# A change to a kernel

A Trainium2 kernel in raw Bass. Each change is traced through the code before it is run; then its result is given, and at the end why.

## The inputs

From the reference program:

~~~python
D_MODEL = 2048
BATCH = 1
SEQ = 256
DEPTH = 2
PLE_DIM = 256
N_MIXERS = 2
RET_HEADS = 8
RET_QK_DIM = D_MODEL // RET_HEADS
RET_V_DIM = 2 * D_MODEL // RET_HEADS
RET_PROJ = 2 * RET_HEADS * RET_QK_DIM + 2 * RET_HEADS * RET_V_DIM
RET_CHUNK = 128
ROPE_BASE = 10000.0
POOL_WIDTH = 2 * D_MODEL
POOL_WINDOWS = (2, 4, 8, 16)
POOL_GROUPS = len(POOL_WINDOWS)
POOL_GROUP_DIM = POOL_WIDTH // POOL_GROUPS
N_RET_LAYERS = (DEPTH + 1) // 2
N_POOL_LAYERS = DEPTH // 2
NORM_EPS = 1e-6
GN_EPS = 1e-5
kernel_name = "retnet_pool_interleaved_hybrid"
_drawn_inputs = setup_inputs
def setup_inputs(seed: int = 0) -> dict:
    key = jax.random.key(seed)
    ks = jax.random.split(key, 16)
    nrm = jax.random.normal
    f32 = jnp.float32
    x = nrm(ks[0], (BATCH, SEQ, D_MODEL), f32)
    p = nrm(ks[1], (DEPTH, BATCH, SEQ, PLE_DIM), f32)
    ret_norm = 1.0 + 0.02 * nrm(ks[2], (N_RET_LAYERS, D_MODEL), f32)
    ret_w_in = nrm(ks[3], (N_RET_LAYERS, D_MODEL, RET_PROJ), f32) * D_MODEL ** -0.5
    ret_w_out = nrm(ks[4], (N_RET_LAYERS, RET_HEADS * RET_V_DIM, D_MODEL), f32) * (RET_HEADS * RET_V_DIM) ** -0.5
    pool_norm = 1.0 + 0.02 * nrm(ks[5], (N_POOL_LAYERS, D_MODEL), f32)
    pool_w_in = nrm(ks[6], (N_POOL_LAYERS, D_MODEL, 2 * POOL_WIDTH), f32) * D_MODEL ** -0.5
    pool_w_group = nrm(ks[7], (N_POOL_LAYERS, POOL_GROUPS, POOL_GROUP_DIM, POOL_GROUP_DIM), f32) * POOL_GROUP_DIM ** -0.5
    pool_scale = 1.0 + 0.1 * nrm(ks[8], (N_POOL_LAYERS, POOL_WIDTH), f32)
    pool_w_out = nrm(ks[9], (N_POOL_LAYERS, POOL_WIDTH, D_MODEL), f32) * POOL_WIDTH ** -0.5
    ple_norm = 1.0 + 0.02 * nrm(ks[10], (DEPTH, D_MODEL), f32)
    ple_w_gate = nrm(ks[11], (DEPTH, D_MODEL, D_MODEL), f32) * D_MODEL ** -0.5
    ple_w_proj = nrm(ks[12], (DEPTH, PLE_DIM, D_MODEL), f32) * PLE_DIM ** -0.5
    final_norm = 1.0 + 0.02 * nrm(ks[13], (D_MODEL,), f32)
    return {"x": x, "p": p, "ret_norm": ret_norm, "ret_w_in": ret_w_in, "ret_w_out": ret_w_out,
            "pool_norm": pool_norm, "pool_w_in": pool_w_in, "pool_w_group": pool_w_group,
            "pool_scale": pool_scale, "pool_w_out": pool_w_out, "ple_norm": ple_norm,
            "ple_w_gate": ple_w_gate, "ple_w_proj": ple_w_proj, "final_norm": final_norm}
def setup_inputs(seed=0):
    import zlib
    import numpy as np
    out = dict(_drawn_inputs(seed))
    spreads = {}
    factors = {'ret_norm': 2.847, 'pool_norm': 5.36, 'ple_norm': 50.847, 'final_norm': 7.686}
    for name, (base, spread) in spreads.items():
        noise = np.random.default_rng([zlib.crc32(name.encode()), seed]).standard_normal(out[name].shape)
        drawn = base * np.exp(spread * noise) if base else spread * noise
        out[name] = __import__('jax').numpy.asarray(drawn.astype(out[name].dtype))
    for name, factor in factors.items():
        out[name] = (out[name] * factor).astype(out[name].dtype)
    return out
~~~

## The kernel

This version passes the check below. Parts that the changes do not touch are left out, as marked.

~~~python
from contextlib import ExitStack
import concourse.bass as bass
from concourse import mybir
F32 = mybir.dt.float32
F32R = mybir.dt.float32r
I32 = mybir.dt.int32
U16 = mybir.dt.uint16
ALU = mybir.AluOpType
ACT = mybir.ActivationFunctionType
AX = mybir.AxisListType
P = 128
D = 2048
TT = 2
SEQ = TT * P
COL = 512
NC = D // COL
KD = D // P
HEADS = 8
DK = D // HEADS
WINDOWS = (2, 4, 8, 16)
GROUPS = len(WINDOWS)
GDIM = 2 * D // GROUPS
KG = GDIM // P
# ... lines 24 to 26 left out
UNIT = 2
# ... lines 28 to 30 left out
KD_U = KD // UNIT
RO_U = COL // P // UNIT
PO_U = KG // UNIT
HEAD_U = 3 * KD_U + NC * RO_U
GROUP_U = 4 * KD_U + 2 * PO_U + NC * PO_U
EMB_U = NC
GATE_U = NC * KD_U
RET0 = 0
RET1 = 3 * KD_U
CLOSE_A = RET1 + (HEADS - 1) * HEAD_U
POOL0 = CLOSE_A + EMB_U + NC * RO_U + GATE_U
POOL1 = POOL0 + 4 * KD_U + 2 * PO_U
CLOSE_B = POOL1 + (GROUPS - 1) * GROUP_U
UNITS = CLOSE_B + EMB_U + NC * PO_U + GATE_U
PIECES = UNITS * UNIT // PIECE
STAGES = 5
MAGIC = 0x5F3759DF
NEWTON = 3
LAST = ((0, 0, COL, "C"), (1, 0, COL, "C"))
RS_STEPS = 3 + 3 * NEWTON
HEAD_STEPS = 3 + RS_STEPS
O_RET = (HEADS - 2) * NC
WARM = 18
PAD = WINDOWS[-1] // 2
WINDOW_STEPS = 5
U_FIRST = (KD_U + 3, 2 * KD_U + 3)
U_LATER = (2 * KD_U - 2, 3 * KD_U - 2)
# ... lines 58 to 71 stand in the diff
    def __init__(self, eng, sem):
        self.eng, self.sem, self.n, self.base = eng, sem, 0, 0
    def mark(self, ins):
        ins.then_inc(self.sem, 1)
        self.n += 1
    def wait(self):
        self.eng.wait_ge(self.sem, self.base + self.n)
def trunk(nc, stream, first0, first1, x, xT, pT, gains, pool_scale, final_gain, rope, decay, wider, counts, ident, out):
    with ExitStack() as ctx:
        def sb(name, shape, dt):
            return ctx.enter_context(nc.sbuf_tensor(name, shape, dt))
        def sem(name):
            return ctx.enter_context(nc.semaphore(name))
        idn = sb("idn", [P, P], F32)
        gain = sb("gain", [P, STAGES - 1, KD], F32)
        pscale = sb("pscale", [P, GROUPS * KG], F32)
# ... lines 88 to 99 left out
        sb("line_pad", [P, (-nc.sbuf_base % LINE) // 32 * 8], F32)
        w_raw = sb("w_raw", [P, RAW, PIECE * COL], F32)
        w_hi = sb("w_hi", [P, RING, UNIT * COL], F32R)
        w_lo = sb("w_lo", [P, RING, UNIT * COL], F32R)
        xa_hi = sb("xa_hi", [P, KD, SEQ], F32R)
        xa_lo = sb("xa_lo", [P, KD, SEQ], F32R)
        oT0 = nc.sbuf_base
        oT_hi = sb("oT_hi", [P, KG, SEQ], F32R)
        oT_lo = sb("oT_lo", [P, KG, SEQ], F32R)
        h = sb("h", [P, TT, D], F32)
        emb0 = nc.sbuf_base
        emb = sb("emb", [P, TT, D], F32)
        def turn_buffers(name, a, b, c):
            return (nc.alloc_sbuf_tensor_at("halves" + name, [P, TT, 2, COL], U16, offset=a),
                    nc.alloc_sbuf_tensor_at("halvesT" + name, [P, 2 * COL // P, SEQ], U16, offset=b),
                    nc.alloc_sbuf_tensor_at("words" + name, [P, COL // P, SEQ], F32, offset=c))
        in_emb = turn_buffers("_e", emb0, emb0 + 4096, emb0 + 8192)
# ... lines 117 to 122 stand in the diff
        arena0 = nc.sbuf_base
        assert arena0 % LINE == 0
        sb("arena", [P, ARENA_KB * 256], F32)
        def at(name, kb, shape, dt):
            return nc.alloc_sbuf_tensor_at(name, shape, dt, offset=arena0 + kb * 1024)
        ropec = at("ropec", 0, [P, TT, DK], F32)
        ropes = at("ropes", 4, [P, TT, DK], F32)
        dec = at("dec", 8, [P, HEADS, SEQ], F32)
        qk = at("qk", 16, [P, TT, COL], F32)
        qk2 = at("qk2", 20, [P, TT, COL], F32)
        pr = at("pr", 20, [P, SEQ + P], F32)
        pr_hi = at("pr_hi", 22, [P, SEQ + P], F32R)
# ... lines 135 to 139 left out
        first = nc.alloc_sbuf_tensor_at("first", [P, KD + UNIT * (SEQ + COL)], F32, offset=emb0 + 8192)
# ... lines 141 to 146 left out
        pr_lo = at("pr_lo", 44, [P, SEQ + P], F32R)
        xb_hi = at("xb_hi", 0, [P, KD, SEQ], F32R)
        xb_lo = at("xb_lo", 16, [P, KD, SEQ], F32R)
        u = at("u", 0, [P, TT, COL], F32)
        uT = at("uT", 4, [P, 4, SEQ], F32)
        dT_hi = at("dT_hi", 8, [P, KG, SEQ], F32R)
        dT_lo = at("dT_lo", 16, [P, KG, SEQ], F32R)
        gm = at("gm", 24, [P, 2, TT, COL], F32)
        sums = [nc.alloc_sbuf_tensor_at(f"sums{i}", [P, 4, PAD + SEQ], F32,
                                        offset=arena0 + 32 * 1024 + i * 4 * (PAD + SEQ) * 4) for i in range(2)]
        d_tmp = sums[0][:, :, PAD:]
        wide = at("wide", 43, [P, GROUPS * (GROUPS - 1)], F32)
# ... lines 159 to 165 stand in the diff
        first_landed = [sem(f"first_landed{b}") for b in range(UNIT)]
        xT_landed = [sem(f"xT_landed{c}") for c in range(NC)]
        first_hi = sem("first_hi")
        first_lo = sem("first_lo")
        x0_hi = sem("x0_hi")
        x0_ready = sem("x0_ready")
        zero_ready = sem("zero_ready")
        gain_landed = sem("gain_landed")
        x_landed = [sem(f"x_landed{c}") for c in range(NC)]
        p_landed = sem("p_landed")
        rope_landed = sem("rope_landed")
        dec_landed = sem("dec_landed")
# ... lines 178 to 189 left out
        xT_ready = sem("xT_ready")
# ... lines 191 to 198 left out
        halves_ready = sem("halves_ready")
        halvesT_landed = sem("halvesT_landed")
# ... lines 201 to 217 left out
        h_ready = sem("h_ready")
# ... lines 219 to 221 left out
        d_ready = sem("d_ready")
        psig_ready = sem("psig_ready")
        pg_ready = sem("pg_ready")
        m_ready = sem("m_ready")
        mT_done = sem("mT_done")
        mT_hi = sem("mT_hi")
        mT_ready = sem("mT_ready")
        fin_ready = sem("fin_ready")
        out_v = sem("out_v")
        out_a = sem("out_a")
        tile_done = sem("tile_done")
        z_tile = sem("z_tile")
        ssq_tile = sem("ssq_tile")
        rs_tile = sem("rs_tile")
        fin_tile = sem("fin_tile")
        h_tile = sem("h_tile")
        dve_step = sem("dve_step")
        block = ctx.enter_context(nc.Block())
        @block.sync
        def _(sp):
            def x_chunk(c):
                sp.dma_start(h[:, :, c * COL:(c + 1) * COL],
                             x[:, c * COL:(c + 1) * COL].rearrange("(t p) d -> p t d", p=P)).then_inc(x_landed[c], 16)
            def piece(s):
                sp.dma_start(w_raw[:, s, :], stream[s, :, :]).then_inc(w_landed[s], 16)
            sp.dma_start(first[:, 0:KD + SEQ + COL], first0).then_inc(first_landed[0], 16)
            sp.dma_start(w_raw[:, 0, UNIT * COL:], stream[0, :, UNIT * COL:]).then_inc(w_landed[0], 16)
            def xT_part(c):
                cols = x_cols(4 * c, 4 * c + 4)
                sp.dma_start(xT_raw[:, cols], xT[:, cols]).then_inc(xT_landed[c], 16)
# ... lines 252 to 256 left out
            xT_part(1)
            x_chunk(0)
            piece(2)
            x_chunk(1)
            piece(3)
            xT_part(2)
            x_chunk(2)
            next_round(1, 0)
            x_chunk(3)
            xT_part(3)
            next_round(1, 1)
            sp.dma_start(ropec[:], rope[0]).then_inc(rope_landed, 16)
            sp.dma_start(ropes[:], rope[1]).then_inc(rope_landed, 16)
            next_round(1, 2)
            next_round(1, 3)
            def transpose_halves(bufs):
                for t in range(TT):
                    sp.dma_start_transpose(bufs[1][:, :, t * P:(t + 1) * P],
                                           bufs[0][:, t, :, :].rearrange("p two n -> p (two n)")).then_inc(halvesT_landed, 16)
            def pieces(u0, u1, loop, n, turns, bufs):
                for q in range(u0 // 2, u1 // 2):
                    for j, u in enumerate(turns):
                        if u == 2 * q - u0:
                            sp.wait_ge(halves_ready, n + (2 * j + 2))
                            sp.sem_inc(turn_begun, 1)
                            transpose_halves(bufs[j])
                    next_round(loop + q // RAW, q % RAW)
# ... lines 284 to 296 stand in the diff
            sp.wait_ge(out_v, 3)
            sp.wait_ge(out_a, 3)
            sp.dma_start(out[P:, 0:2 * COL], emb[:, 1, 0:2 * COL]).then_inc(stored, 16)
            sp.wait_ge(out_v, 4)
            sp.dma_start(out[P:, 3 * COL:], emb[:, 1, 3 * COL:]).then_inc(stored, 16)
            sp.wait_ge(stored, 4 * 16)
        @block.gpsimd
        def _(pool):
            pool.wait_ge(xT_landed[NC - 1], 16)
            pool.dma_start(idn[:], ident).then_inc(idn_landed, 16)
            pool.dma_start(gain[:], gains).then_inc(gain_landed, 16)
            pool.dma_start(pscale[:], pool_scale).then_inc(pscale_landed, 16)
# ... lines 309 to 317 left out
        def _(pe):
# ... lines 319 to 326 left out
                    mm = pe.matmul(acc[pair][t][:, 0:n], xl, wh, start=False, stop=last and b == UNIT - 1)
                return mm
            def unit(u, base, pair, hi, lo, k0, first, last, seg=0):
                pe.wait_ge(lo_ready, base + (u + 1))
                for t in range(TT):
                    mm = products(t, (seg + u) % RING, pair, hi, lo, k0, first, last)
                mm.then_inc(unit_used, 1)
            def transpose4(src, tiles):
                for j in range(4):
                    for t in range(TT):
                        mm = pe.transpose(side[j // 2][:, (j % 2) * SEQ + t * P:(j % 2) * SEQ + (t + 1) * P],
                                          src(t)[:, tiles + j * P:tiles + (j + 1) * P], idn[:])
# ... lines 339 to 350 stand in the diff
                transpose4(lambda t: yn[:, t, :], 0).then_inc(yT_done, 1)
            def qk_transposes(hd):
                pe.wait_ge(qk_ready, hd + 1)
                transpose4(lambda t: qk[:, t, :], 0).then_inc(qkT_done, 1)
            def scores(hd):
                pe.wait_ge(qkT_ready, hd + 1)
                for keys, queries, o in ((slice(0, P), slice(0, SEQ), 0), (slice(P, SEQ), slice(P, SEQ), SEQ)):
                    for j in range(2):
                        st = side[0][:, o:o + queries.stop - queries.start]
                        kh, kl = qkT_hi[:, 2 + j, keys], qkT_lo[:, 2 + j, keys]
                        qh, ql = qkT_hi[:, j, queries], qkT_lo[:, j, queries]
                        pe.matmul(st, kh, qh, start=j == 0, stop=False)
# ... lines 363 to 390 left out
            def first_head():
                first_units()
                for u, (pair, k) in enumerate(FIRST):
# ... lines 394 to 435 left out
            def group(g, base, first, seg):
                o = 0 if first else NC * PO_U
# ... lines 438 to 440 left out
                for k in range(KD_U):
                    if first and k % 2 == 0:
                        pe.wait_ge(xT_ready, NC + k // 2 + 1)
                    unit(k, base, "A", xa_hi, xa_lo, k * UNIT, k == 0, k == KD_U - 1, seg)
                    if first and k == 1:
                        h_transposes(2, NC - 1)
# ... lines 447 to 452 left out
                if not first:
                    pe.wait_ge(m_ready, n2)
                    pe.wait_ge(mT_ready, n2)
                    for c in range(NC):
# ... lines 457 to 462 left out
                        for k in range(PO_U):
                            unit(2 * KD_U + c * PO_U + k, base, "BACB"[c], oT_hi, oT_lo, k * UNIT, k == 0,
                                 k == PO_U - 1, seg)
# ... lines 466 to 479 left out
                for k in range(PO_U):
                    unit(4 * KD_U + o + k, base, "A", dT_hi, dT_lo, k * UNIT, k == 0, k == PO_U - 1, seg)
                if not first:
                    pe.wait_ge(o_read, g * NC + (O_RET + NC))
                for k in range(PO_U):
                    unit(4 * KD_U + PO_U + o + k, base, "B", dT_hi, dT_lo, k * UNIT, k == 0, k == PO_U - 1, seg)
            def close(layer, base, seg, ou):
                for c in range(EMB_U):
# ... lines 488 to 513 left out
                last = EMB_U + NC * ou + GATE_U
                if layer == 1:
                    last -= RING
                for u in range(EMB_U, last):
                    c, k = divmod(u - EMB_U, ou)
                    z, kz = divmod(u - EMB_U - NC * ou, KD_U)
                    if c < NC:
                        if k == 0 and c in (1, 2):
                            pe.wait_ge(e_read, z0 + c + 2)
                        if k == 0 and c == 3:
                            pe.wait_ge(h_ready, h0 + 1)
                        unit(u, base, "BACB"[c], oT_hi, oT_lo, k * UNIT, k == 0, k == ou - 1, seg)
                    else:
                        if kz == 0 and z < 3:
                            pe.wait_ge(h_ready, h0 + z + 2)
                        if kz == 0 and z == 3:
                            pe.wait_ge(z_read, z0 + 2)
                        if z == 0 and kz % 2 == 0:
                            pe.wait_ge(xT_ready, NC * (2 * layer) + kz // 2 + 1)
                        unit(u, base, "ACBC"[z], xb_hi, xb_lo, kz * UNIT, kz == 0, kz == KD_U - 1, seg)
# ... lines 534 to 539 stand in the diff
            first_head()
            with pe.Fori(1, HEADS) as hd:
                head(hd, hd * HEAD_U + (RET1 - HEAD_U))
            close(0, CLOSE_A, CLOSE_A % RING, RO_U)
            group(0, POOL0, True, POOL0 % RING)
            with pe.Fori(1, GROUPS) as g:
                group(g, g * GROUP_U + (POOL1 - GROUP_U), False, POOL1 % RING)
            close(1, CLOSE_B, CLOSE_B % RING, PO_U)
            for i, (t, a, n, pair) in enumerate(LAST):
                for k in range(KD_U - RING, KD_U):
                    if i == 0:
                        pe.wait_ge(lo_ready, UNITS - KD_U + k + 1)
                    mm = products(t, (UNITS - KD_U + k) % RING, pair, xb_hi, xb_lo, k * UNIT, False, k == KD_U - 1, a, n)
                mm.then_inc(tile_done, 1)
        @block.scalar
        def _(act):
# ... lines 556 to 565 left out
                if stage * NC + c:
                    act.wait_ge(ssq_ready, stage * NC + c)
                if stage == 0:
                    act.wait_ge(x_landed[c], 16)
                for t in range(TT):
                    sq = act.activation(junk[:, t, :], h[:, t, c * COL:(c + 1) * COL],
                                        ACT.Square, accum_out=ssq[:, stage, t, c:c + 1])
                sq.then_inc(ssq_ready, 1)
            def stream_hi(stage, c):
                hi = xb_hi if stage % 2 else xa_hi
                if (stage, c) in BY_PE:
                    act.wait_ge(hT_done, BY_PE.index((stage, c)) + 1)
                for j in range(4):
                    k = 4 * c + j
                    src = side[j // 2][:, (j % 2) * SEQ:(j % 2 + 1) * SEQ]
                    if (stage, c) not in BY_PE:
                        src = in_close[stage // 3][2][:, j, :]
                    cp = act.activation(hi[:, k, :], src, ACT.Copy, scale=gain[:, stage, k:k + 1])
                    if j % 2:
                        cp.then_inc(hT_hi, 1)
            def x0_hi_part(k):
                act.wait_ge(xT_landed[k // 4], 16)
                if k == UNIT:
                    act.wait_ge(x0_ready, UNIT)
                act.activation(xa_hi[:, k, :], xT_raw[:, x_cols(k, k + 1)], ACT.Copy, scale=gain0[:, k:k + 1]).then_inc(x0_hi, 1)
            def first_units_hi():
                for u in range(2):
                    for b in range(UNIT):
                        if u == 0:
                            act.wait_ge(first_landed[b], 16)
                        if u == 1 and b == 0:
                            act.wait_ge(w_landed[0], 16)
                        i = u * UNIT + b
                        act.copy(w_hi[:, u, b * COL:(b + 1) * COL], w_first[b] if u == 0 else w_raw[:, 0, i * COL:(i + 1) * COL]
                                 ).then_inc((first_hi, hi_ready)[b], 1)
            def v_hi_part(hd, done):
                act.wait_ge(unit_used, done)
                for t in range(TT):
                    act.activation(v_hi[:, t, :], acc["C"][t][:], ACT.Copy, scale=rs[:, 0, t:t + 1]).then_inc(v_hi_ready, 1)
            def pr_hi_part(hd):
                act.wait_ge(pr_whole, hd + 1)
                act.copy(pr_hi[:], pr[:]).then_inc(pr_hi_ready, 1)
            def halves_of(src, bufs):
                for t in range(TT):
                    act.copy(bufs[0][:, t, :, :], src[:, t, :].bitcast(U16).rearrange("p (n two) -> p two n", two=2)
                             ).then_inc(halves_ready, 1)
            def words_of(n, bufs, dst):
                act.wait_ge(halvesT_landed, n * (16 * TT) + 16 * TT)
                for i in range(2):
                    act.copy(dst[:].bitcast(U16).rearrange("p k (n two) -> p two k n", two=2)[:, i, :, :],
                             bufs[1][:, 4 * i:4 * i + 4, :]).then_inc(words_ready, 1)
            def h_halves(stage, c):
                act.wait_ge(h_ready, NC * (stage - 1) + c + 1)
                halves_of(h[:, :, c * COL:(c + 1) * COL], in_close[stage // 3])
            def h_words(stage, c, turn):
                bufs = in_close[stage // 3]
                if stage > 1 and c:
                    act.wait_ge(xT_ready, NC * (stage - 1) + c)
                words_of(turn, bufs, bufs[2])
                act.wait_ge(words_ready, turn * 2 + 2)
                stream_hi(stage, c)
            def qk_halves(hd):
                act.wait_ge(qk_ready, hd + 1)
                halves_of(qk, in_emb)
            def qk_words(hd):
                act.wait_ge(yT_ready, hd)
                words_of(hd * 2 - 1, in_emb, words)
                act.wait_ge(words_ready, hd * 4)
                for b in range(2):
                    act.copy(qkT_hi[:, 2 * b:2 * b + 2, :], words[:, 2 * b:2 * b + 2, :]).then_inc(qkT_hi_ready, 1)
            def y_halves(hd):
                act.wait_ge(y_gated, hd + 1)
                halves_of(yn, in_emb)
            def y_words(hd):
                act.wait_ge(qkT_ready, hd + 1)
                words_of(hd * 2, in_emb, words)
# ... lines 642 to 669 left out
            def finished(n, stage):
                act.wait_ge(h_ready, n + 1)
                squares(stage, n % NC)
# ... lines 673 to 677 left out
            def u_halves(n):
                act.wait_ge(u_ready, n + 1)
                halves_of(u, in_emb)
            def uT_part(n, turn):
                if not (isinstance(n, int) and n == 0):
                    act.wait_ge(d_scaled, n)
                words_of(turn, in_emb, uT)
            def m_halves(n, c):
                act.wait_ge(m_ready, n + 1)
                halves_of(gm[:, c, :, :], in_emb)
            def m_words(n, k0, c, turn):
                if c:
                    act.wait_ge(mT_ready, n)
                words_of(turn, in_emb, words)
                act.wait_ge(words_ready, turn * 2 + 2)
# ... lines 693 to 739 left out
                    if u == (2 * KD_U + o if not first else 20):
                        pr_hi_part(hd)
                    if u == 2 * KD_U + 2:
                        if first:
                            act.wait_ge(rs_ready, 1)
                        v_hi_part(hd, base + 2 * KD_U)
            def group(g, base, first, seg, landings):
                o = 0 if first else NC * PO_U
                n2 = g * 2
                turn = POOL_TURNS if first else POOL_TURNS - 2 + g * 4
                turns = U_FIRST if first else U_LATER
                for u in range(4 * KD_U + 2 * PO_U + o):
# ... lines 752 to 761 stand in the diff
                    if not first and u == KD_U - 2:
                        m_words(n2 - 2, g * KG - KG, 0, turn)
                        m_halves(n2 - 1, 1)
                    if not first and u == 2 * KD_U - 3:
                        m_words(n2 - 1, g * KG - KG // 2, 1, turn + 1)
                    if u == KD_U + 2:
                        if first:
                            act.wait_ge(rs_ready, 3)
                        u_part(n2, "A", base + KD_U)
                    if u == 2 * KD_U + 2:
                        u_part(n2 + 1, "C", base + 2 * KD_U)
                    for i, at_u in enumerate(turns):
                        if u == at_u:
                            u_halves(n2 + i)
                        if u == at_u + LANDING:
                            uT_part(n2 + i, turn + (i if first else i + 2))
                        if u == at_u + LANDING + WINDOW_STEPS + 1:
# ... lines 779 to 783 left out
            def close(layer, base, ou):
                seg = base % (2 * RAW)
                turn0 = (TURNS, CLOSE_TURNS)[layer]
                for u in range(EMB_U + NC * ou + GATE_U):
                    split_hi(u, base, seg, landed(base))
                    if u == 3 and layer == 1:
                        m_hi_part(2 * GROUPS - 2, (GROUPS - 1) * KG, 0)
                    if u == 2 and layer == 0:
                        g_sigmoid(HEADS - 1, base)
                    if u == 5:
                        if layer == 0:
                            y_hi_part(HEADS - 1)
                        else:
                            m_hi_part(2 * GROUPS - 1, (GROUPS - 1) * KG + KG // 2, 1)
# ... lines 798 to 818 stand in the diff
            act.activation(warm[:], junk[:, 0, 0:1], ACT.Sigmoid)
            head(0, RET0, True, landed(0))
            with act.Fori(1, HEADS) as hd:
                head(hd, hd * HEAD_U + (RET1 - HEAD_U), False,
                     lambda u: hd * (HEAD_U // 8 * 16) + ((RET1 - HEAD_U + u) // 8 + 1) * 16)
            act.wait_ge(gain_landed, 16)
            close(0, CLOSE_A, RO_U)
            act.wait_ge(pscale_landed, 16)
            group(0, POOL0, True, POOL0 % 8, landed(POOL0))
            with act.Fori(1, GROUPS) as g:
                group(g, g * GROUP_U + (POOL1 - GROUP_U), False, POOL1 % 8,
                      lambda u: g * (GROUP_U // 8 * 16) + ((POOL1 - GROUP_U + u) // 8 + 1) * 16)
            close(1, CLOSE_B, PO_U)
# ... lines 832 to 858 left out
        def _(dve):
# ... lines 860 to 865 left out
            def rsqrt(dst, src, scale, eps):
                w = dst.shape[-1]
                nx, nt, ni = (a[:, 0:w] for a in (nx2, nt2, ni2))
                own.mark(dve.tensor_scalar(nx, src, scale, eps, ALU.mult, ALU.add))
# ... lines 870 to 872 left out
                own.mark(dve.tensor_scalar(dst.bitcast(I32), ni, -1, MAGIC, ALU.mult, ALU.add))
                own.wait()
                for i in range(NEWTON):
                    own.mark(dve.scalar_tensor_tensor(out=nt, in0=dst, scalar=-0.5, in1=nx, op0=ALU.mult, op1=ALU.mult))
                    own.wait()
                    own.mark(dve.tensor_tensor(nt, nt, dst, ALU.mult))
                    own.wait()
                    ins = dve.scalar_tensor_tensor(out=dst, in0=nt, scalar=1.5, in1=dst, op0=ALU.add, op1=ALU.mult)
# ... lines 881 to 883 left out
                return ins
            def row_scale(stage):
                dve.wait_ge(ssq_ready, NC * (stage + 1))
                own.mark(dve.tensor_reduce(rstd[:], ssq[:, stage, :, :], AX.X, ALU.add))
                own.wait()
                rsqrt(rs[:, stage, :], rstd[:], 1.0 / D, NORM_EPS).then_inc(rs_ready, 1)
                dve.wait_ge(rs_ready, stage + 1)
            def stream_lo(stage, c):
                hi, lo = (xb_hi, xb_lo) if stage % 2 else (xa_hi, xa_lo)
                for j in range(4):
                    k = 4 * c + j
                    if j % 2 == 0:
                        dve.wait_ge(hT_hi, 2 * (NC * (stage - 1) + c) + j // 2 + 1)
                    src = side[j // 2][:, (j % 2) * SEQ:(j % 2 + 1) * SEQ]
                    if (stage, c) not in BY_PE:
                        src = in_close[stage // 3][2][:, j, :]
                    ins = dve.scalar_tensor_tensor(
                        out=lo[:, k, :], in0=src,
                        scalar=gain[:, stage, k:k + 1], in1=hi[:, k, :].bitcast(F32), op0=ALU.mult, op1=ALU.subtract)
                ins.then_inc(xT_ready, 1)
            def x0_lo_part(k):
                dve.wait_ge(x0_hi, k + 1)
                dve.scalar_tensor_tensor(out=xa_lo[:, k, :], in0=x_first[k] if k < UNIT else xT_raw[:, x_cols(k, k + 1)], scalar=gain0[:, k:k + 1],
                                         in1=xa_hi[:, k, :].bitcast(F32), op0=ALU.mult, op1=ALU.subtract
                                         ).then_inc(x0_ready, 1)
            def first_units_lo():
                for u in range(2):
                    for b in range(UNIT):
                        if u == 0:
                            dve.wait_ge(first_landed[b], 16)
                            dve.tensor_scalar(xa_hi[:, b, :], x_first[b], gain0[:, b:b + 1], None, ALU.mult).then_inc(x0_hi, 1)
# ... lines 915 to 921 left out
            def rotate(hd, done):
                dve.wait_ge(unit_used, done)
                for t in range(TT):
                    heads = acc["A"][t][:].rearrange("p (two d) -> p two d", d=DK)
                    dve.scalar_tensor_tensor(out=qk[:, t, :].rearrange("p (two d) -> p two d", d=DK), in0=heads,
# ... lines 927 to 929 left out
                    swapped = acc["A"][t][:].rearrange("p (h i two) -> p h i two", two=2, i=DK // 2)[:, :, :, ::-1]
                    ins = dve.scalar_tensor_tensor(
                        out=qk2[:, t, :].rearrange("p (h i two) -> p h i two", two=2, i=DK // 2), in0=swapped,
                        scalar=rs[:, 0, t:t + 1],
                        in1=ropes[:, t, :].rearrange("p (i two) -> p i two", two=2).unsqueeze(1)
# ... lines 935 to 1000 left out
            def window_step(g, n, i, turn):
                a, b = sums[(i + 1) % 2], sums[i % 2]
                core = slice(PAD, PAD + SEQ)
                if i == 0:
                    dve.wait_ge(words_ready, turn * 2 + 2)
# ... lines 1006 to 1084 left out
                        decay_scores(hd)
                    if u == (2 * KD_U + o + 1 if not first else 21):
                        pr_lo_part(hd)
                    if u == 2 * KD_U + 2:
                        v_lo_part(hd)
                    if u == 2 * KD_U + o + 7:
                        normalise(hd)
            def group(g, base, first, seg):
                o = 0 if first else NC * PO_U
                n2 = g * 2
                turn = POOL_TURNS if first else POOL_TURNS - 2 + g * 4
                turns = U_FIRST if first else U_LATER
                for u in range(4 * KD_U + 2 * PO_U + o):
# ... lines 1098 to 1106 stand in the diff
                        for b in sums:
                            own.mark(dve.memset(b[:, :, 0:PAD], 0.0))
                    if not first and u == 2:
                        mix(n2 - 1, 1, "B", base)
                    if not first and u == KD_U - 2:
                        m_lo_part(n2 - 2, g * KG - KG, 0)
                    if not first and u == 2 * KD_U - 3:
                        m_lo_part(n2 - 1, g * KG - KG // 2, 1)
                    for c in range(NC):
                        if not first and u == 2 * KD_U + PO_U * (c + 1) + 2:
                            dve.wait_ge(unit_used, base + (2 * KD_U + PO_U * (c + 1)))
                            for t in range(TT):
                                hc = h[:, t, c * COL:(c + 1) * COL]
                                ins = dve.tensor_tensor(hc, acc["BACB"[c]][t][:], hc, ALU.add)
                            ins.then_inc(o_read, 1)
                    for i, at_u in enumerate(turns):
                        step = u - at_u - LANDING
                        if first and i == 0 and step == 0:
                            dve.wait_ge(inv_landed, 32)
                        if 0 <= step <= WINDOW_STEPS:
                            window_step(g, n2 + i, step, turn + (i if first else i + 2))
# ... lines 1128 to 1133 left out
                    if u == 4 * KD_U + o + PO_U + 2:
                        mix(n2, 0, "A", base + (4 * KD_U + o + PO_U))
            def close(layer, base, ou):
                seg = base % (2 * RAW)
                for u in range(EMB_U + NC * ou + GATE_U):
                    split_lo(u, base, seg)
                    if u == 3 and layer == 1:
                        m_lo_part(2 * GROUPS - 2, (GROUPS - 1) * KG, 0, True)
# ... lines 1142 to 1144 left out
                        else:
                            mix(2 * GROUPS - 1, 1, "B", base)
                    if u == 5:
                        if layer == 0:
                            y_lo_part(HEADS - 1, True)
                        else:
                            m_lo_part(2 * GROUPS - 1, (GROUPS - 1) * KG + KG // 2, 1, True)
                    for c in range(NC):
                        e = EMB_U + ou * (c + 1)
                        if u == e + 2:
                            dve.wait_ge(unit_used, base + e)
                            for t in range(TT):
# ... lines 1157 to 1163 stand in the diff
                            row_scale(2 * layer + 1)
                        if u == z + 2:
# ... lines 1166 to 1174 stand in the diff
                dve.wait_ge(h_ready, 3 * NC + c + 1)
                dve.tensor_tensor(emb[:, :, c * COL:(c + 1) * COL], h[:, :, c * COL:(c + 1) * COL],
                                  fgain[:, c * COL:(c + 1) * COL].unsqueeze(1).to_broadcast([P, TT, COL]), ALU.mult
                                  ).then_inc(fin_ready, 1)
            dve.memset(junk[:, 0, :], 0.0).then_inc(zero_ready, 1)
            head(0, RET0, True)
            start = own.n
            own.n = 0
            with dve.Fori(1, HEADS) as hd:
                own.base = hd * HEAD_STEPS + (start - HEAD_STEPS)
                head(hd, hd * HEAD_U + (RET1 - HEAD_U), False)
            assert own.n == HEAD_STEPS, own.n
            own.base, own.n = 0, start + (HEADS - 1) * HEAD_STEPS
            dve.wait_ge(gain_landed, 16)
            close(0, CLOSE_A, RO_U)
            dve.wait_ge(pscale_landed, 16)
            group(0, POOL0, True, POOL0 % 8)
            start, steps = own.n, 2 * WINDOW_STEPS
            own.n = 0
            with dve.Fori(1, GROUPS) as g:
                own.base = g * steps + (start - steps)
                group(g, g * GROUP_U + (POOL1 - GROUP_U), False, POOL1 % 8)
            assert own.n == steps, own.n
            own.base, own.n = 0, start + (GROUPS - 1) * steps
            close(1, CLOSE_B, PO_U)
# ... lines 1200 to 1271 left out
def _stream(ret_in, ret_out, pool_in, pool_group, pool_out, gate_w, proj_w):
# ... lines 1273 to 1299 left out
    for g in range(GROUPS):
        product(pool_in, KD, 0, (g * GDIM, COL))
        product(pool_in, KD, 0, (g * GDIM + COL, COL))
        if g:
            chunks(pool_out, KG, (g - 1) * KG)
        for c in range(2):
            product(pool_in, KD, 0, (2 * D + g * GDIM + c * COL, COL))
        for c in range(2):
            product(pool_group[g], KG, 0, (c * COL, COL))
    chunks(proj_w[1], KP, 0)
    chunks(pool_out, KG, (GROUPS - 1) * KG)
    chunks(gate_w[1], KD, 0)
    assert n[0] == UNITS
    return stream
def kernel(x, p, ret_norm, ret_w_in, ret_w_out, pool_norm, pool_w_in, pool_w_group, pool_scale, pool_w_out,
# ... lines 1315 to 1326 left out
    arrays = {
# ... lines 1328 to 1334 left out
        "pool_scale": a["pool_scale"][0].reshape(GROUPS * KG, P).T,
# ... lines 1336 to 1345 left out
~~~

## The check

Each version is built for the chip and then run in the instruction-level simulator with its race detector on. The run must end, and the outputs must be finite and agree with the reference within bounds. A version can fail by a data race, a semaphore race, a deadlock, NaN or inf, wrong values, a read of memory that it has not written, or a refusal by the build. The simulator fills memory that was never written with NaN and refuses most reads of bytes that still belong to an earlier tile.

## Change 1, to the kernel above

~~~diff
--- before.py
+++ after.py
@@ -58,14 +58,14 @@
 LANDING = 7
 TURNS = 2 * (HEADS - 1)
 Z0 = EMB_U + NC * RO_U
-H_TURNS = (tuple((2, c, Z0 + KD_U * (c + 1) + 4) for c in range(NC - 1)),
-           ())
-BY_PE = [(1, c) for c in range(0, NC)] + [(2, NC - 1)] + [(3, c) for c in range(NC)]
-JOIN = (None, 4, 7)
-AHEAD = 10
-LATE = Z0 + KD_U * (NC - 1) + 4 + JOIN[2] - (Z0 + GATE_U)
+Z1 = EMB_U + NC * PO_U
+H_TURNS = (tuple((2, c, Z0 + KD_U * (c + 1) + 6, Z0 + KD_U * (c + 1) + (13 if c < 2 else 11)) for c in range(NC - 1)),
+           tuple((3, c, EMB_U + PO_U * (c + 1) + 3, join) for c, join in enumerate((Z1 - 3, Z1 + 1, Z1 + 4))))
+BY_PE = [(1, c) for c in range(NC)] + [(2, c) for c in range(NC - 1, NC)] + [(3, c) for c in range(NC - 1, NC)]
 POOL_TURNS = TURNS + len(H_TURNS[0])
 CLOSE_TURNS = POOL_TURNS + 4 * GROUPS - 2
+LATE = 3
+LAST_X = 6
 FIRST = [(p, k) for k in range(4) for p in "AC"] + [("A", k) for k in range(4, KD_U)] + [("C", k) for k in range(4, KD_U)]
 FIRST_X = {FIRST.index(("A", k)): k for k in range(1, KD_U)}
 class Steps:
@@ -117,6 +117,7 @@
         words = in_emb[2]
         pT_hi = sb("pT_hi", [P, 2, KP, SEQ], F32R)
         pT_lo = sb("pT_lo", [P, 2, KP, SEQ], F32R)
+        sig0 = nc.sbuf_base
         sig = sb("sig", [P, TT, COL], F32)
         p_raw = sig[:].rearrange("p t (k n) -> p t k n", n=SEQ)
         ARENA_KB = 48
@@ -159,7 +160,8 @@
         inv = at("inv", 44, [P, GROUPS, SEQ], F32)
         fgain = at("fgain", 32, [P, D], F32)
         half_oT = KG // 2 * SEQ * 4
-        in_close = (turn_buffers("_r", oT0 + half_oT, oT0 + KG * SEQ * 4 + half_oT, arena0 + 32 * 1024),)
+        in_close = (turn_buffers("_r", oT0 + half_oT, oT0 + KG * SEQ * 4 + half_oT, arena0 + 32 * 1024),
+                    turn_buffers("_p", arena0 + 40 * 1024, arena0 + 44 * 1024, sig0))
         acc = {n: [ctx.enter_context(nc.psum_tensor(f"acc{n}{t}", [P, COL], F32)) for t in range(TT)] for n in "ABC"}
         side = [ctx.enter_context(nc.psum_tensor(f"side{b}", [P, COL], F32)) for b in range(2)]
         w_landed = [sem(f"w_landed{s}") for s in range(RAW)]
@@ -284,13 +286,12 @@
             pieces(2 * 2 * RAW, RET1, 0, 0, (), ())
             with sp.Fori(1, HEADS) as hd:
                 pieces(RET1, RET1 + HEAD_U, (hd - 1) * (HEAD_U // (2 * RAW)), hd * 4 - 4, (12, 20), [in_emb] * 2)
-            turns = [at_u + AHEAD - at_u % 2 for _stage, _c, at_u in H_TURNS[0]]
-            pieces(CLOSE_A, POOL0, 0, 2 * TURNS, turns[:-1], [in_close[0]] * len(turns[:-1]))
-            pieces(POOL0, POOL1, 0, 2 * POOL_TURNS - 2, (turns[-1] - (POOL0 - CLOSE_A), 20, 28), [in_close[0], in_emb, in_emb])
+            pieces(CLOSE_A, POOL0, 0, 2 * TURNS, [H_TURNS[0][c][2] + 8 for c in range(2)], [in_close[0]] * 2)
+            pieces(POOL0, POOL1, 0, 2 * TURNS + 4, (H_TURNS[0][2][2] + 8 - (POOL0 - CLOSE_A), 20, 28), [in_close[0], in_emb, in_emb])
             with sp.Fori(1, GROUPS) as g:
                 pieces(POOL1, POOL1 + GROUP_U, (g - 1) * (GROUP_U // (2 * RAW)), g * 8 + (2 * POOL_TURNS - 4), (10, 16, 22, 30),
                        [in_emb] * 4)
-            pieces(CLOSE_B, UNITS, 0, 0, (), ())
+            pieces(CLOSE_B, UNITS, 0, 2 * CLOSE_TURNS, [at_u + 9 for _stage, _c, at_u, _join in H_TURNS[1]], [in_close[1]] * 3)
             sp.wait_ge(out_v, 2)
             sp.wait_ge(out_a, 2)
             sp.dma_start(out[0:P, :], emb[:, 0, :]).then_inc(stored, 16)
@@ -339,12 +340,9 @@
                 return mm
             def h_transposes(stage, c):
                 pe.wait_ge(h_ready, NC * (stage - 1) + c + 1)
-                if stage == 1 and c > 0:
-                    pe.wait_ge(xT_ready, c)
-                if stage == 2:
-                    pe.wait_ge(xT_ready, NC)
-                if stage == 3:
-                    pe.wait_ge(xT_ready, NC * 2 + c)
+                i = BY_PE.index((stage, c))
+                if i:
+                    pe.wait_ge(xT_ready, NC * (BY_PE[i - 1][0] - 1) + BY_PE[i - 1][1] + 1)
                 transpose4(lambda t: h[:, t, :], c * COL).then_inc(hT_done, 1)
             def y_transposes(hd):
                 pe.wait_ge(y_gated, hd + 1)
@@ -534,6 +532,8 @@
                     for cc in range(NC):
                         if u == EMB_U + ou * (cc + 1) and (2 * layer + 1, cc) in BY_PE:
                             h_transposes(2 * layer + 1, cc)
+                        if (2, cc) in BY_PE and cc < NC - 1 and layer == 0 and u == EMB_U + NC * ou + KD_U * (cc + 1) + 1:
+                            h_transposes(2, cc)
             pe.wait_ge(zero_ready, 1)
             for _i in range(WARM):
                 pe.matmul(side[0][:], junk[:, 0, 0:P], junk[:, 0, :], start=True, stop=True)
@@ -752,10 +752,11 @@
                     split_hi(u, base, seg, landings)
                     if first and u == 2:
                         z_sigmoid(0, NC - 1, base)
+                    if first and u == 5:
                         finished(2 * NC - 1, 2)
-                    if first and u == LATE:
+                    if first and H_TURNS[0] and u == LATE:
                         h_words(2, NC - 2, POOL_TURNS - 1)
-                    if first and u == 4:
+                    if first and u == LAST_X:
                         stream_hi(2, NC - 1)
                     if not first and u == 0:
                         m_halves(n2 - 2, 0)
@@ -798,21 +799,28 @@
                     for c in range(NC):
                         if u == c + 3:
                             emb_out(layer, c, base)
-                        if u == EMB_U + NC * ou + 4 + c:
+                        if u == ((Z0 + 4, Z0 + 5, Z0 + 6, Z0 + 7), (Z1 - 7, Z1 - 2, Z1 + 2, Z1 + 7))[layer][c]:
                             finished(2 * layer * NC + c, 2 * layer + 1)
-                        if u == EMB_U + ou * (c + 1) + 3 and (2 * layer + 1, c) in BY_PE:
+                        if u == EMB_U + ou * (c + 1) + 3 and (2 * layer + 1, c) in BY_PE and not (H_TURNS[layer] and layer):
                             stream_hi(2 * layer + 1, c)
                         z = EMB_U + NC * ou + KD_U * (c + 1)
                         if u == z + 2:
                             if c == 0:
                                 act.wait_ge(rs_ready, 2 * layer + 2)
                             z_sigmoid(layer, c, base + z)
-                            finished((2 * layer + 1) * NC + c, 2 * layer + 2)
-                    for i, (stage, c, at_u) in enumerate(H_TURNS[layer]):
-                        if u == at_u + JOIN[stage]:
+                            if layer == 1:
+                                finished((2 * layer + 1) * NC + c, 2 * layer + 2)
+                        if u == z + 4 and layer == 0:
+                            finished(NC + c, 2)
+                        if u == z + 4 and layer == 0 and (2, c) in BY_PE:
+                            stream_hi(2, c)
+                    for i, (stage, c, at_u, join) in enumerate(H_TURNS[layer]):
+                        if u == join:
                             h_words(stage, c, turn0 + i)
                         if u == at_u:
                             h_halves(stage, c)
+                    if H_TURNS[1] and layer == 1 and u == Z1 + 5:
+                        stream_hi(3, NC - 1)
             act.dma_start(first[:, KD + SEQ + COL:], first1).then_inc(first_landed[1], 16)
             act.dma_start(xT_raw[:, x_cols(2, 4)], xT[:, x_cols(2, 4)]).then_inc(xT_landed[0], 16)
             act.wait_ge(zero_ready, 1)
@@ -1098,9 +1106,9 @@
                     split_lo(u, base, seg)
                     if first and u == 2:
                         add_gated(NC - 1)
-                    if first and u == LATE:
+                    if first and H_TURNS[0] and u == LATE:
                         stream_lo(2, NC - 2)
-                    if first and u == 4:
+                    if first and u == LAST_X:
                         stream_lo(2, NC - 1)
                         row_scale(2)
                         dve.wait_ge(xT_ready, 2 * NC)
@@ -1157,7 +1165,7 @@
                                 hc = h[:, t, c * COL:(c + 1) * COL]
                                 ins = dve.tensor_tensor(hc, acc["BACB"[c]][t][:], hc, ALU.add)
                             ins.then_inc(h_ready, 1)
-                        if u == e + 3 and (2 * layer + 1, c) in BY_PE:
+                        if u == e + 3 and (2 * layer + 1, c) in BY_PE and not (H_TURNS[layer] and layer):
                             stream_lo(2 * layer + 1, c)
                         z = EMB_U + NC * ou + KD_U * (c + 1)
                         if c == 0 and u == z + 1:
@@ -1166,9 +1174,13 @@
                             add_gated(layer * NC + c)
                             if layer == 1:
                                 final_gain_on(c)
-                    for stage, c, at_u in H_TURNS[layer]:
-                        if u == at_u + JOIN[stage]:
+                        if u == z + 4 and layer == 0 and (2, c) in BY_PE:
+                            stream_lo(2, c)
+                    for stage, c, at_u, join in H_TURNS[layer]:
+                        if u == join:
                             stream_lo(stage, c)
+                    if H_TURNS[1] and layer == 1 and u == Z1 + 5:
+                        stream_lo(3, NC - 1)
             def final_gain_on(c):
                 if c == 0:
                     dve.wait_ge(fgain_landed, 16)
~~~

### Trace

1. Hunks, in order.
- Constants: new `Z1`, `H_TURNS` with explicit joins for both layers, `BY_PE` cut to (1,0..3), (2,3), (3,3), and `LATE`, `LAST_X`.
- `sig0` names the base of `sig`. `in_close[1]` is `_p`: halves at arena 40K, halvesT at 44K, words at `sig0`.
- SP: transpose turns for close A, group 0 and, new, close B.
- PE: `h_transposes` waits through `BY_PE.index`; a stage 2 call is added.
- ACT and DVE group 0: `finished(7, 2)` at u=5, `stream_hi/lo(2, 2)` at 3, `(2, 3)` at 6.
- ACT and DVE close: positions of `finished`, stage 3 chunks 0..2 through DMA turns, chunk 3 at Z1+5.

2. Numbers. KD_U=8, RO_U=2, PO_U=4, so HEAD_U=32 and GROUP_U=56. CLOSE_A=248, POOL0=292, POOL1=332, CLOSE_B=500, UNITS=552. Z0=12, Z1=20, TURNS=14, POOL_TURNS=17, CLOSE_TURNS=17+16-2=31. `H_TURNS[0]` is (2,0,26,33), (2,1,34,41), (2,2,42,47). `H_TURNS[1]` is (3,0,11,17), (3,1,15,21), (3,2,19,24).

3. Does the third close A join get lost? The close has 44 units, so u=47 is never reached there; 47-44=3=`LATE`, where group 0 runs `h_words(2, NC - 2, POOL_TURNS - 1)` with turn 16 = 14+2. Closed.

4. SP turn counts. Close A: n=28, waits 30 and 32 at positions 34 and 42. Group 0: n=2*14+4=32, waits 34, 36, 38 at 6, 20, 28. Close B: n=62, waits 64, 66, 68 at 20, 24, 28. All positions are even and in range. Turns before close B: 14+3+2+3*4=31, so 62 increments. The counts agree.

5. PE transposes. `BY_PE` indices 4 and 5 are (2,3) and (3,3). (2,3) waits `xT_ready` 4; (3,3) waits 8. ACT waits `hT_done` 5 and 6. The added call needs (2,cc) with cc<3 in `BY_PE`, so it never runs. ACT raises `hT_hi` in stage and chunk order: for stage 3 at 17, 21, 24, 25. DVE uses the same positions. Closed.

6. Can close B stall? PE unit 20 needs `xT_ready` 9 (DVE u=17), unit 22 needs 10 (u=21), unit 24 needs 11 (u=24), unit 26 needs 12 (u=25). PE transposes (3,3) after unit 20, needing `h_ready` 12, which DVE raises at u=22 after `unit_used` base+20. RING is left out, but with a ring of 4 split 25 needs only unit 21, which no later unit blocks. `row_scale(3)` runs on DVE at u=29; the last `finished` of stage 3 is ACT u=27; ACT waits for `rs_ready` 4 at u=30. No cycle shows.

7. Group 0: `finished(7, 2)` at ACT u=5 gives `ssq_ready` 12 before `row_scale(2)` at DVE u=6. PE unit 6 waits for `xT_ready` 8 from DVE u=6, which needs only earlier units. Closed.

8. Bytes of `_p`. halves is 2*2*512*2=4096 bytes, arena 40K to 44K; halvesT is 44K to 48K, the arena's end. `sums[1]` ends at 32768+8448=41216, that is 40.25K, so halves overlaps its last 256 bytes, and also `wide` (43K) and `inv` (44K). Window steps on DVE end in group 3, and `h_halves(3, 0)` waits for `h_ready` 9 from a later DVE add. `fgain` takes 32K to 40K, with no overlap. Their hidden readers cannot be checked further.

9. Words in `sig`: 4*256*4=4096 bytes, exactly `sig`. Could `z_sigmoid(1, 0)` at ACT u=30 overwrite words that DVE still reads? It is given `base + z`, z=28; unit 24 on PE passed `xT_ready` 11, raised by `stream_lo(3, 2)`. Between chunks `h_words` waits `xT_ready` 8+c. Closed.

10. Reuse of the halves buffer in close B. Does each turn finish before the next refill? ACT by position:
- u=11: `h_halves(3, 0)` writes `halves_p`, `halves_ready` to 64.
- u=15: `h_halves(3, 1)` writes the same `bufs[0]`.
- u=17: `h_words(3, 0, 31)` first waits for `halvesT_landed` 31*32+32=1024.
- u=19: `h_halves(3, 2)`; u=21: `h_words(3, 1, 32)`; u=24: `h_words(3, 2, 33)`.
In close A the order is 26/33, 34/41, 42/47, and in groups 1 to 3 it is 0/6, 6/13, 14/21, 22/29: each refill follows the join. Here 15 precedes 17 and 19 precedes 21.

11. Does something else order the u=15 write behind the turn 31 transposes? SP issues them at its position 20 after `sp.wait_ge(halves_ready, n + (2 * j + 2))`, that is 64. `h_halves` waits only for `h_ready` 4*2+1+1=10, raised by DVE from `unit_used` base+12. Units up to 15 need pieces up to position 14, which SP issued before position 20. Thus no landed weight that ACT needs by u=15 implies that the transposes have run. `turn_begun` is raised before the DMA, so even a waiter on it would not learn of completion. The Trainium skill's DMA page says that only the full completion semaphore shows that a transfer is done. The wait for that semaphore stands at u=17. The ACT write of `halves_p` and the DMA read of it are unordered.

12. The same inversion reaches `halvesT_p`. Turn 32's transposes need `halves_ready` 66, met at ACT u=15, and pieces 20 and 22, whose slots hold units 12 to 15 (the wait inside `next_round` is left out). They may overwrite halvesT while ACT reads it at u=17. Their increments also reach the shared `halvesT_landed`, so the wait for 1024 can be met by mixed increments: the skill's DMA page, on why a DMA increments its semaphore by 16, warns of this for two DMAs sharing one semaphore. That is a semaphore race, but it comes after the write of u=15.

13. Weighing. Counts, shapes, indices and progress hold. The faults are, in order: the u=15 write of `halves_p` against turn 31's DMA read, then halvesT and `halvesT_landed` at u=17, then the same again at u=19. In real time the transposes may well finish before u=15, so values might be right, but no printed wait orders them. The forecast is a data race on `halves_p`, with the semaphore race as the nearest alternative.

Verdict before the run: it fails with a data race (chance of passing: 14 in 100).

### Result

The version failed with a data race.

~~~text
RaceCondition: Single-core race (core 0)
WRITE(halves_p_82) without proper synchronization with prior op READ(halves_p_82) that updates halvesT_landed to 1008, but this WRITE only waited on halvesT_landed >= 992. The prior op is SDMA packets on HWDGE queue of SP (qSPDynamicHW) engines 0,1,2,3,4,5,6,7,8,9,10,11,12,13,14,15 (#332 on engine 0).
Prior Instruction I-684 :  SP DmaTransposeAnt out=[dt.uint16@halvesT_p_83_set:[[2048, 128], [256, 8], [1, 128]]] in=[dt.uint16@halves_p_82_set:[[2048, 128], [1, 1024]]] tile_src_rows=16 tile_src_cols=128  update:S[halvesT_landed]+=16
Current Instruction I-5637 : ACT TensorCopy wait:S[h_ready]>=10 out=[dt.uint16@halves_p_82_set:[[2048, 128], [1, 1024]]] in=[dt.uint16@h_set+1024:[[8192, 128], [1, 2], [2, 512]]]  update:S[halves_ready]++1
~~~

## Trying a fix

Steps 10 and 11 found it: I-5637 is the u=15 refill, waiting only `h_ready` 10; I-684 is turn 31's first transpose, 992 to 1008. Here the refills can be put behind the previous `h_words`, which waits for that completion. Moving them to u=17 and 21 also cures steps 12 and 13's `halvesT` reuse.

~~~diff
--- before.py
+++ after.py
@@ -61,5 +61,5 @@
 Z1 = EMB_U + NC * PO_U
 H_TURNS = (tuple((2, c, Z0 + KD_U * (c + 1) + 6, Z0 + KD_U * (c + 1) + (13 if c < 2 else 11)) for c in range(NC - 1)),
-           tuple((3, c, EMB_U + PO_U * (c + 1) + 3, join) for c, join in enumerate((Z1 - 3, Z1 + 1, Z1 + 4))))
+           tuple((3, c, at_u, join) for c, (at_u, join) in enumerate(((EMB_U + PO_U + 3, Z1 - 3), (Z1 - 3, Z1 + 1), (Z1 + 1, Z1 + 4)))))
 BY_PE = [(1, c) for c in range(NC)] + [(2, c) for c in range(NC - 1, NC)] + [(3, c) for c in range(NC - 1, NC)]
 POOL_TURNS = TURNS + len(H_TURNS[0])
~~~

The pairs become 11/17, 17/21 and 21/24; at a shared position the loop runs the earlier join first. Its `halvesT_landed` and `words_ready` waits then protect both buffers and separate the counts. SP positions become 20, 26 and 30, even and in range. With a likely ring of 4, the unchanged joins still precede the PE stalls. A left-out wait or another reader of the arena or `sig` bytes could still fail it, but that risk looks small. Chance of passing: 84 in 100.

The patched version passed the check.

The run confirms that u = 11, 17 and 21 pass with the joins unchanged; it was not run on a chip. The patch cures the fault. It gives up filling `halves_p` before the previous join, and two SP turns move to 26 and 30. A `halvesT_landed` wait inside `h_halves` would guard only `halves_p`; `halvesT_p` would still need turns held behind joins. The ring of 4 in the forecast is a guess at left-out lines.

## Why change 1 failed

The deciding rule comes from the code and the message: a buffer that a DMA reads may be rewritten by a compute engine only where the write is ordered, here by a wait, after that DMA's completion. The Trainium skill's DMA page says that only the full increment shows completion, so a chip has no order either, and a late transpose could carry chunk 1's data into chunk 0 (not run). Before the change `BY_PE` held every stage 3 chunk and close B had no DMA turns, so no DMA transpose there read a staging buffer.

The trace in hindsight. The forecast was right. Step 11 decided it, with step 10's table of copies and joins. One detail of step 8 is false: `halves_p` ends at 44K of the arena, where `inv` begins, so it is `halvesT_p` (44K to 48K) that overlaps `inv`; the verdict did not rest on it. Step 6 assumed a ring of 4, and steps 11 and 12 rested in part on the left-out body of `next_round`. The result settles the u = 15 write only. Step 12's second fault, on `halvesT_p` and the shared semaphore, is not reported. The patched version lacks it by its order: turn 32 waits for `halves_ready` 66, now raised after the u = 17 join, and turn 33 for 68, raised after the u = 21 join.

To carry over. When a schedule change moves the fill and join points of a staging buffer that a DMA reads, list both in issue order and check that each refill of the same buffer by a compute engine is ordered, here by a wait, after the full completion of the DMA that read it. If two such DMAs may be in flight, check that they write disjoint bytes, and that they have separate landing semaphores unless each wait counts the full increments of both.
